# A change to a kernel

A Trainium2 kernel in raw Bass for eight cores. Each change is traced through the code before it is run; then its result is given, and at the end why.

## The inputs

From the reference program:

~~~python
D_MODEL = 2048
BATCH = 8
SEQ = 2048
DEPTH = 1
MEM_LEN = 256
NORM_EPS = 1e-6
MIX_WIDTH = D_MODEL
POOL_WIDTH = MIX_WIDTH // 2
POOL_WINDOWS = (2, 4, 8, 16)
POOL_GROUP = POOL_WIDTH // len(POOL_WINDOWS)
RWKV_WIDTH = MIX_WIDTH - POOL_WIDTH
RWKV_HEAD = 64
RWKV_HEADS = RWKV_WIDTH // RWKV_HEAD
GN_EPS = 64e-5
DECAY_LORA = max(32, int(round(1.8 * RWKV_WIDTH ** 0.5 / 32)) * 32)
AAA_LORA = max(32, int(round(1.8 * RWKV_WIDTH ** 0.5 / 32)) * 32)
GATE_LORA = max(32, int(round(0.6 * RWKV_WIDTH ** 0.8 / 32)) * 32)
SHIFT_COLS = 3 * RWKV_WIDTH + DECAY_LORA + AAA_LORA + GATE_LORA
IN_COLS = POOL_WIDTH + SHIFT_COLS
XATTN_HEADS = 4
XATTN_HEAD_DIM = D_MODEL // XATTN_HEADS
MOE_GROUPS = 4
MOE_EXPERTS_PER_GROUP = 4
MOE_EXPERTS = MOE_GROUPS * MOE_EXPERTS_PER_GROUP
MOE_TOPK = 2
MOE_FF = D_MODEL // 4
kernel_name = "hybrid_pool_rwkv7_memxattn_hmoe"
def setup_inputs(seed: int = 0) -> dict:
    key = jax.random.key(seed)
    ks = iter(jax.random.split(key, 40))
    f32 = jnp.float32
    L, D, C = DEPTH, D_MODEL, RWKV_WIDTH
    def nrm(shape, scale):
        return jax.random.normal(next(ks), shape, f32) * scale
    def gain(shape, base=1.0):
        return base + 0.02 * jax.random.normal(next(ks), shape, f32)
    def unif(shape, lo, hi):
        return jax.random.uniform(next(ks), shape, f32, lo, hi)
    return {
        'x': nrm((BATCH, SEQ, D), 1.0),
        'mem': nrm((BATCH, MEM_LEN, D), 1.0),
        'norm_mix_g': gain((L, D)),
        'w_in': nrm((L, D, IN_COLS), D ** -0.5),
        'pool_w': nrm((L, len(POOL_WINDOWS), POOL_GROUP, POOL_GROUP), POOL_GROUP ** -0.5),
        'pool_scale': gain((L, POOL_WIDTH)),
        'rwkv_mu': unif((L, SHIFT_COLS), 0.0, 1.0),
        'rwkv_w0': unif((L, C), -6.5, -1.5),
        'rwkv_w2': nrm((L, DECAY_LORA, C), 0.5 * DECAY_LORA ** -0.5),
        'rwkv_a0': nrm((L, C), 0.1),
        'rwkv_a2': nrm((L, AAA_LORA, C), AAA_LORA ** -0.5),
        'rwkv_g2': nrm((L, GATE_LORA, C), GATE_LORA ** -0.5),
        'rwkv_k_k': gain((L, C), 0.85),
        'rwkv_k_a': gain((L, C)),
        'rwkv_r_k': nrm((L, RWKV_HEADS, RWKV_HEAD), 0.1),
        'rwkv_ln_w': gain((L, C)),
        'rwkv_ln_b': nrm((L, C), 0.02),
        'w_out': nrm((L, MIX_WIDTH, D), MIX_WIDTH ** -0.5),
        'norm_xattn_g': gain((L, D)),
        'norm_mem_g': gain((L, D)),
        'xattn_w_q': nrm((L, D, D), D ** -0.5),
        'xattn_w_kv': nrm((L, D, 2 * D), D ** -0.5),
        'xattn_w_o': nrm((L, D, D), D ** -0.5),
        'norm_ffn_g': gain((L, D)),
        'moe_w_group': nrm((L, D, MOE_GROUPS), D ** -0.5),
        'moe_b_group': nrm((L, MOE_GROUPS), 0.01),
        'moe_w_expert': nrm((L, D, MOE_EXPERTS), D ** -0.5),
        'moe_b_expert': nrm((L, MOE_EXPERTS), 0.01),
        'moe_w_gate': nrm((L, MOE_EXPERTS, D, MOE_FF), D ** -0.5),
        'moe_w_up': nrm((L, MOE_EXPERTS, D, MOE_FF), D ** -0.5),
        'moe_w_down': nrm((L, MOE_EXPERTS, MOE_FF, D), MOE_FF ** -0.5),
        'norm_final_g': gain((D,)),
    }
~~~

## The kernel

This version passes the check below. Parts that the changes do not touch are left out, as marked.

~~~python
import heapq
import numpy as np
import concourse.bass as bass
import concourse.mybir as mybir
from concourse.bass_utils import run_bass_kernel_spmd
from contextlib import ExitStack
F32 = mybir.dt.float32
BF16 = mybir.dt.bfloat16
I32 = mybir.dt.int32
AF = mybir.ActivationFunctionType
ALU = mybir.AluOpType
AX = mybir.AxisListType
IOA = bass.IndirectOffsetOnAxis
D = 2048
# ... lines 15 to 17 left out
CDEC = float(np.exp(-0.5))
WORDS = 53140
# ... lines 20 to 42 left out
    def next(self):
        b = self.b[self.i % len(self.b)]
        self.i += 1
        return b.fresh()
# ... lines 47 to 51 left out
class Sched:
    ENG = ("pe", "act", "dve", "pool", "sp")
    def __init__(self, nc, es, pre="", nslots=None):
# ... lines 55 to 58 left out
        self.slots = {e: [es.enter_context(nc.semaphore(f"{pre}d_{e}{i}")) for i in range(n)] for e, n in nslots.items()}
        self.ops = []
        self.regions = []
    def op(self, eng, fn, dur, R=(), W=(), P=(), tbl=None, nbytes=0, after=(), bias=0.0, mode=None):
        o = Op()
        o.eng, o.fn, o.dur, o.tbl, o.bytes, o.bias, o.mode = eng, fn, dur, tbl, nbytes, bias, mode
# ... lines 65 to 89 left out
    def mm(self, items, R=(), W=(), P=(), pre=None, **kw):
# ... lines 91 to 121 left out
        for items, R in steps:
# ... lines 123 to 129 left out
    def act(self, out, in_, func, R=(), W=(), P=(), **kw):
        n = fsz(in_)
        dur = (192 + 0.758 * n) if in_.space == "PSUM" else (203 + 0.833 * n)
        for v in kw.values():
            if not isinstance(v, float):
                dur += 60
        return self.op("act", lambda e: e.activation(out=out, in_=in_, func=func, **kw), dur, R, W, P, tbl=TBL.get(func))
    def tt(self, out, a, b, op, R=(), W=(), P=(), eng="dve", after=()):
        n = fsz(out)
        ps = "PSUM" in (a.space, b.space)
        fast = out.dtype == BF16 and a.dtype == BF16 and b.dtype == BF16
        dur = self._dve(n, ps, fast) * (1.6 if eng == "pool" else 1)
        return self.op(eng, lambda e: e.tensor_tensor(out=out, in0=a, in1=b, op=op), dur, R, W, P, after=after)
    def stt(self, out, a, s, b, op0, op1, R=(), W=(), P=(), eng="dve"):
        n = fsz(out)
        dur = self._dve(n, "PSUM" in (a.space, b.space), False) * (1.6 if eng == "pool" else 1)
        return self.op(eng, lambda e: e.scalar_tensor_tensor(out=out, in0=a, scalar=s, in1=b, op0=op0, op1=op1), dur, R, W, P)
# ... lines 147 to 154 left out
    def cp(self, out, a, R=(), W=(), P=(), eng="dve"):
# ... lines 156 to 160 left out
    def red(self, out, a, op, R=(), W=(), P=()):
        return self.op("dve", lambda e: e.tensor_reduce(out=out, in_=a, axis=AX.X, op=op), 60 + 1.23 * fsz(a), R, W, P)
    def memset(self, out, v, W=(), P=(), eng="dve"):
        return self.op(eng, lambda e: e.memset(out, v), 60 + 0.5 * fsz(out), (), W, P)
    def dma(self, eng, out, in_, R=(), W=(), P=(), **kw):
        n = 1
        for s in out.shape:
            n *= s
        nb = n * sum(4 if a.dtype == F32 else 2 for a in (out, in_) if a.space == "DRAM")
        extra = {k: kw.pop(k) for k in list(kw) if k not in ("after", "bias")}
        return self.op(eng, lambda e: e.dma_start(out=out, in_=in_, **extra), 550.0 if eng == "pool" else 60.0, R, W, P, nbytes=nb, **kw)
# ... lines 172 to 178 left out
    def part(self, off, n):
        b = self.alloc(off, n)
        b.a = self.big[:, off:off + n]
        return b
# ... lines 183 to 271 left out
    def emit(self):
# ... lines 273 to 278 left out
        for o in order:
# ... lines 280 to 319 left out
            if not isinstance(r, list):
# ... lines 321 to 324 left out
        self.final = [(self.sem[e], cnt[e]) for e in self.ENG if cnt[e]] + [(s, v) for s, v, _ in slot_n.values()]
        self.ops = []
    def all_sems(self):
        return list(self.sem.values()) + [s for v in self.slots.values() for s in v]
# ... lines 329 to 332 left out
class Al:
    def __init__(self, S, big, start, end):
        self.S, self.big, self.top, self.end = S, big, start, end
    def _b(self, w):
        b = self.S.alloc(self.top, w)
        a = self.big[:, self.top:self.top + w]
        self.top += w
        assert self.top <= self.end, (self.top, self.end)
        return b, a
    def f32(self, n):
        b, a = self._b(n)
        b.a = a
        return b
    def bf16(self, n):
        b, a = self._b((n + 1) // 2)
        b.a = a.bitcast(BF16)[:, 0:n]
        return b
    def f32s(self, k, n):
        return Ring([self.f32(n) for _ in range(k)])
    def bf16s(self, k, n):
        return Ring([self.bf16(n) for _ in range(k)])
def r3(ap, a):
    return ap.rearrange("p (a b) -> p a b", a=a)
# ... lines 356 to 361 stand in the diff
NCST = 932
QT = 512
YB = 2
HS = [slice(0, 64), slice(64, 128)]
def bc(ap, shape, dim):
    return ap.unsqueeze(dim).to_broadcast(shape)
def build(stop=99, fallback=True):
    nc = bass.Bass("TRN2", target_bir_lowering=False)
    def din(name, shape):
        return nc.dram_tensor(name, list(shape), F32, kind="ExternalInput").ap()
    def dint(name, shape, dt=BF16):
        return nc.dram_tensor(name, list(shape), dt, kind="Internal").ap()
    x = din("x", [T, D])
    mem = din("mem", [256, D])
    w_rkv = din("w_rkv", [24, 128, 2048])
    w_pl = din("w_pl", [8, 128, 2048])
    w_lo = din("w_lo", [128, 16 * 288])
# ... lines 379 to 382 left out
    w_out = din("w_out", [D, D])
    w_qT = din("w_qT", [D, D])
    w_kv = din("w_kv", [32, 128, 2048])
    w_o = din("w_o", [D, D])
# ... lines 387 to 389 left out
    wu_l = din("wu_l", [16, 4, 128, 2048])
    wd_l = din("wd_l", [16, 4, 128, 2048])
    gB = din("gB", [4, 128, D])
    gcol = din("gcol", [128, 64])
    pvd = din("pv", [128, NPV])
# ... lines 395 to 401 stand in the diff
    vod = dint("vod", [128, 8, D])
    wec = [dint(n, [16, 4, 128, 2112])[:, :, :, 0:2048] for n in ("wgc", "wuc", "wdc")]
    wel = (wg_l, wu_l, wd_l)
    with ExitStack() as es:
        S = Sched(nc, es)
# ... lines 407 to 413 stand in the diff
        mSI, mL = al.bf16(128), al.bf16(64)
        rmask = al.bf16(QT)
# ... lines 416 to 427 stand in the diff
        ld(identb, "ident", 128, "pool")
        S.dma("sp", pv.a[:, 0:NPV], pvd, P=[pv])
        ld(blk1, "blk1", 128)
        ld(cent, "cent", 64, "pool")
        ld(i64b, "i64", 64, "pool")
        ld(mSI, "mSI", 128, "pool")
        ld(mL, "mL", 64, "pool")
# ... lines 435 to 448 stand in the diff
        pvR.w = pv.p[0]
        S.ts(pvs("nmu", 27), pv.a[:, PV["mu_rkv"]:PV["mu_rkv"] + 27], -1.0, ALU.mult, 1.0, ALU.add, R=[pvR], P=[pv])
        S.ts(pvs("nw0", 16), pv.a[:, PV["w0"]:PV["w0"] + 16], -1.0, ALU.mult, R=[pvR], P=[pv])
        S.ts(pvs("omka", 8), pvs("k_a", 8), -1.0, ALU.mult, 1.0, ALU.add, R=[pvR], P=[pv])
        for nm, v in (("one", 1.0), ("tiny", 1e-24), ("epsg", 64e-5), ("epsn", 1e-6)):
            S.memset(pvs(nm, 1), v, P=[pv])
        def pvc(name, j=0):
            c = PV[name] + j
            return pv.a[:, c:c + 1]
        m = Al(S, big, CONST_W, WORDS)
# ... lines 459 to 465 stand in the diff
        stg = m.bf16s(2, 512)
# ... lines 467 to 473 stand in the diff
        pooled = m.bf16s(3, QT)
        lo1r, sg1r, sg2r = m.bf16s(2, QT), m.bf16s(2, QT), m.bf16s(2, QT)
        lw, lv, g2a, g2b = m.bf16(1024), m.bf16(1024), m.bf16(1024), m.bf16(1024)
        shb, pbb = m.f32(32), m.f32(128)
        shq, pbq = [Buf() for _ in range(27)], [Buf() for _ in range(8)]
# ... lines 479 to 482 left out
        a_ = Al(S, big, WORDS - 3 * D, WORDS)
        first = [a_.f32(D) for _ in range(3)]
# ... lines 485 to 493 left out
        def rstd_from(st):
            S.act(st.a[:, 1:2], st.a[:, 0:1], AF.Ln, R=[st, pv], P=[st], scale=1.0 / D, bias=pvc("epsn"))
            return S.act(st.a[:, 2:3], st.a[:, 1:2], AF.Exp, R=[st], P=[st], scale=-0.5)
        def evac(dst, ps, R, W=(), P=()):
# ... lines 498 to 501 left out
        def transposes(srcs, dst3, R, W=(), P=(), ring=None):
# ... lines 503 to 506 left out
        def norm_tile(src, xt, g0, dst3, dbuf):
            xt.fresh()
            st = sts.next()
            S.dma("sp", xt.a, src, W=[xt])
            S.act(dst3, r3(xt.a, 16), AF.Square, R=[xt], P=[st, dbuf], accum_out=st.a[:, 0:1])
            jk = S.ops[-1]
            rstd_from(st)
            S.act(xt.a, xt.a, AF.Copy, R=[xt, st], W=[xt], scale=st.a[:, 2:3])
            for q in range(4):
                b = pr.next()
                S.mm([(b.a[:, j * 128:(j + 1) * 128], xt.a[:, (q * 4 + j) * 128:(q * 4 + j + 1) * 128], identf.a, True, True, dict(is_transpose=True)) for j in range(4)], R=[xt, identf], W=[b])
                S.tt(dst3[:, q * 4:q * 4 + 4], r3(b.a, 4), bc(gc.a[:, g0 + q * 4:g0 + q * 4 + 4], [128, 4, 128], 2), ALU.mult, R=[b, gc], P=[dbuf], after=[jk])
        hn = {}
        def st_norm(i):
# ... lines 521 to 527 stand in the diff
        S.memset(g2b.a, 0.0, W=[g2b])
        for b_ in sg2r.b:
            S.memset(b_.a, 0.0, W=[b_])
        S.memset(shb.a, 0.0, W=shq)
        S.memset(pbb.a, 0.0, W=pbq)
        S.dma("pool", lw.a[0:64, :], w2, P=[lw])
        S.dma("pool", lv.a[64:128, :], a2, P=[lv])
        S.dma("pool", g2a.a, g2[0:128, :], W=[g2a])
# ... lines 536 to 542 stand in the diff
        GLr = [m.f32s(3, 8) for _ in range(8)]
        Zc, Sc = [m.f32(64) for _ in range(8)], [m.bf16(64) for _ in range(8)]
        bonr = m.f32s(2, QT)
        NBr, KBr = m.bf16s(2, 1024), m.bf16s(2, 1024)
        TVr, TBr, TKr = [m.bf16s(2, QT) for _ in range(3)]
        TTr = m.bf16s(1, QT)
        Wp = m.bf16s(2, 1024)
        Np = m.bf16s(2, QT)
        Zr, Sb = m.f32s(2, 64), m.bf16s(4, 64)
        ysq = m.f32(QT)
        mixr = m.bf16s(3, QT)
        M_TOP = m.top
        def proj(wb, n, tq):
            b = pr.next()
            hnT = r3(hn[tq].a, 16)
# ... lines 558 to 569 stand in the diff
            S.stt(z.a[0:n, :], b.a[0:n, :], nmu, q.a[0:n, 0:QT], ALU.mult, ALU.add, R=[b, q, pv], W=[z])
            S.cp(c, q.a[0:n, QT:QT + 1], R=[q], W=[shq[j]])
        def wload(src):
# ... lines 573 to 579 stand in the diff
            lo1, sg1, sg2 = lo1q[tq], sg1q[tq], sg2q[tq]
# ... lines 581 to 587 stand in the diff
                if bi == 0:
                    S.act(lo1.a[64:128, :], z.a[64:128, :], AF.Copy, R=[z], P=[lo1])
                    S.act(z.a[0:64, :], z.a[0:64, :], AF.Exp, R=[z], W=[z], scale=-2.0)
                    S.act(z.a[0:64, :], z.a[0:64, :], AF.Ln, R=[z, pv], W=[z], bias=pvc("one")[0:64])
                    S.act(z.a[0:64, :], z.a[0:64, :], AF.Exp, R=[z], W=[z], scale=-1.0)
                    S.ts(lo1.a[0:64, :], z.a[0:64, :], 2.0, ALU.mult, -1.0, ALU.add, R=[z], P=[lo1])
                else:
                    dst = (sg1, sg2)[bi - 1]
                    S.act(z.a[0:n, :], z.a[0:n, :], AF.Exp, R=[z], W=[z], scale=-1.0)
                    S.act(z.a[0:n, :], z.a[0:n, :], AF.Ln, R=[z, pv], W=[z], bias=pvc("one")[0:n])
                    S.act(dst.a[0:n, :], z.a[0:n, :], AF.Exp, R=[z], W=[dst], scale=-1.0)
        def pool_piece(k, st_):
            tq, r = k
            gi, cc = divmod(r, 2)
            w = (2, 4, 8, 16)[gi]
            st_ = st_.setdefault(tq, {})
            if cc == 0:
                st_["pw"] = pwr.next()
                S.dma("pool", r3(st_["pw"].a, 2), pool_w[gi].rearrange("(c p) d -> p c d", p=128), W=[st_["pw"]])
            if tq % 2 == 0:
                pws[r] = wload(w_pl[r])
            b = proj(pws[r], 128, tq)
# ... lines 610 to 612 left out
            S.act(p.a[:, 16:16 + QT], b.a, AF.Copy, R=[b], P=[p])
            S.cp(pc, p.a[:, QT:QT + 16], R=[p], W=[pbq[r]])
            src, sh, n = p, 1, 0
            while sh < w:
                dst = (pta, ptb)[n % 2]
                lo = 2 * sh - 1
                S.tt(dst.a[:, lo:16 + QT], src.a[:, lo:16 + QT], src.a[:, lo - sh:16 + QT - sh], ALU.add, R=[src], W=[dst])
                src, sh, n = dst, sh * 2, n + 1
            po = pooled.next()
            S.stt(po.a, src.a[:, 16:16 + QT], 1.0 / w, p.a[:, 16:16 + QT], ALU.mult, ALU.subtract, R=[src, p], W=[po])
            if tq == 0:
                o = (pta, ptb)[n % 2]
                S.tt(o.a[:, 0:16], src.a[:, 16:32], rcnt.a[:, gi * 16:(gi + 1) * 16], ALU.mult, R=[src, rcnt], W=[o])
                S.tt(po.a[:, 0:16], o.a[:, 0:16], p.a[:, 16:32], ALU.subtract, R=[o, p], W=[po])
            st_.setdefault("po", {})[cc] = po
            if cc == 1:
                pw3 = r3(st_["pw"].a, 2)
                for db in range(2):
                    b = pr.next()
                    S.mm([(b.a, pw3[:, c, db * 128:(db + 1) * 128], st_["po"][c].a, c == 0, c == 1) for c in range(2)],
# ... lines 633 to 640 stand in the diff
        units = [dict(hp=h, q=q) for q, h in order]
        uw = {}
        marks = []
        def st_proj(u):
            U = units[u]
            hp, q = U["hp"], U["q"]
            if q % 2 == 0:
                uw[hp] = [wload(w_rkv[t * 8 + hp]) for t in (1, 0, 2)]
            for i, t in enumerate((1, 0, 2)):
                b = proj(uw[hp][i], 128, q)
                z = zr[t].next()
                shifted(b, 128, t, t * 8 + hp, pvc("mu_rkv", t * 8 + hp), pvc("nmu", t * 8 + hp), z)
                U["rkv"[t]] = z
        def st_prep(u):
            U = units[u]
            hp, q = U["hp"], U["q"]
            cs = slice(hp * 128, (hp + 1) * 128)
            k, r, v = U["k"], U["r"], U["v"]
            for t, lx, bias in ((tS, lw, "nw0"), (tA, lv, "na0")):
                b = pr.next()
                S.mm([(b.a, lx.a[:, cs], lo1q[q].a, True, True)], R=[lx, lo1q[q]], W=[b])
                S.act(t.a, b.a, AF.Exp, R=[b, pv], W=[t], scale=-1.0, bias=pvc(bias, hp))
                S.act(t.a, t.a, AF.Ln, R=[t, pv], W=[t], bias=pvc("one"))
                S.act(t.a, t.a, AF.Exp, R=[t], W=[t], scale=-1.0)
            S.op("dve", lambda e: e.tensor_tensor_scan(out=tC.a, data0=rmask.a, data1=tS.a, initial=0.0, op0=ALU.mult, op1=ALU.add), 1260.0,
                 R=[rmask, tS], W=[tC])
            S.act(tQ.a, k.a, AF.Square, R=[k, pv], W=[tQ], scale=pvc("k_k", hp))
            b = pr.next()
# ... lines 669 to 687 stand in the diff
            S.stt(tS.a, r.a, pvc("r_k", hp), tX.a, ALU.mult, ALU.mult, R=[r, tX, pv], W=[tS])
            b = pr.next()
            S.mm([(b.a, blk1.a, tS.a, True, True)], R=[blk1, tS], W=[b])
            bon = bonr.next()
            S.tt(bon.a, b.a, v.a, ALU.mult, R=[b, v], W=[bon])
# ... lines 693 to 695 left out
        def st_solve(u):
            U = units[u]
            AR, BK, vb = U["AR"], U["BK"], U["vb"]
            A3, B3, V3 = r3(AR.a, 8), r3(BK.a, 8), r3(vb.a, 8)
            NB, KB = NBr.next(), KBr.next()
# ... lines 701 to 703 left out
            S.mm(quad(lambda h, c: Q8[HS[h], c, :], lambda h, c: A3[HS[h], c, 0:64], lambda h, c: B3[HS[h], c, 0:64], 64), R=[AR, BK], W=[s1])
            S.tt(r3(N0.a, 8), Q8, bc(mL.a, [128, 8, 64], 1), ALU.mult, R=[s1, mL], W=[N0])
            S.mm(quad(lambda h, c: P8[HS[h], c, :], lambda h, c: B3[HS[h], c, 0:64], lambda h, c: A3[HS[h], c, :], 128), R=[AR, BK], W=[pair])
            S.tt(r3(NB.a, 8), P8, mb, ALU.mult, R=[pair, mSI], W=[NB])
            S.mm(quad(lambda h, c: P8[HS[h], c, :], lambda h, c: B3[HS[h], c, 64:128], lambda h, c: A3[HS[h], c, :], 128), R=[AR, BK], W=[pair])
            S.tt(r3(KB.a, 8), P8, mb, ALU.mult, R=[pair, mSI], W=[KB])
            tr = []
            for ring, src, idm in ((TVr, lambda h, c: V3[HS[h], c, :], cent), (TBr, lambda h, c: B3[HS[h], c, 0:64], i64b), (TKr, lambda h, c: B3[HS[h], c, 64:128], i64b)):
                t = ring.next()
                S.mm(quad(lambda h, c: Q8[HS[h], c, :], src, lambda h, c: idm.a[HS[h], :], 64), R=[BK, vb, idm], W=[s1])
# ... lines 714 to 755 left out
        def st_chain(u):
            U = units[u]
            A3, N3, K3, V3, B3, C3 = [r3(U[n].a, 8) for n in ("AR", "NB", "KB", "TV", "TB", "TK")]
            AR, NB, KB, TV, TB, TK, GL = [U[n] for n in ("AR", "NB", "KB", "TV", "TB", "TK", "GL")]
            Y3 = r3(bky.a, 8)
            bky.fresh()
            hp, chain = U["hp"], chains[U["hp"]]
            ys_ = []
            for c in range(8):
# ... lines 765 to 769 left out
                if Sp is not None:
                    it += [(cza[HS[h], :], A3[HS[h], c, 0:64], Sp.a[HS[h], :], False, True) for h in range(2)]
                S.mm(it, R=[KB, TV, TB, TK, AR] + ([Sp] if Sp else []), P=[bkc])
                Z = Zr.next() if c < 7 else Zc[hp].fresh()
                if Sp is None:
                    S.cp(Z.a, cza, R=[bkc], W=[Z])
                else:
                    S.stt(Z.a, chain["Z"].a, chain["G"][0], cza, ALU.mult, ALU.add, R=[chain["Z"], chain["G"][1], bkc], W=[Z])
                ys_.append((c, Sp))
                if c % YB == YB - 1:
                    it = []
                    for c_, Sq in ys_:
                        g = []
                        for h in range(2):
                            y = Y3[HS[h], c_, :]
                            if Sq is not None:
                                g.append((y, Sq.a[HS[h], :], A3[HS[h], c_, 64:128], True, False))
# ... lines 787 to 789 left out
                    S.mm(it, R=[AR, NB, KB, TV] + [Sq for _, Sq in ys_ if Sq], P=[bky])
                    ys_ = []
                marks.append(S.ops[-1])
                Sn = Sb.next() if c < 7 else Sc[hp].fresh()
                S.act(Sn.a, Z.a, AF.Copy, R=[Z, GL], W=[Sn], scale=GL.a[:, c:c + 1])
                chain.update(S=Sn, Z=Z, G=(GL.a[:, c:c + 1], GL))
        def st_y(u):
            U = units[u]
            hp, q = U["hp"], U["q"]
            cs = slice(hp * 128, (hp + 1) * 128)
# ... lines 800 to 802 left out
            S.act(ysq.a, b.a, AF.Ln, R=[b, pv], W=[ysq], scale=1.0 / 64, bias=pvc("epsg"))
            S.act(ysq.a, ysq.a, AF.Exp, R=[ysq], W=[ysq], scale=-0.5)
            S.tt(ysq.a, bky.a, ysq.a, ALU.mult, R=[bky, ysq], W=[ysq])
            S.stt(ysq.a, ysq.a, pvc("ln_w", hp), U["bon"].a, ALU.mult, ALU.add, R=[ysq, U["bon"], pv], W=[ysq])
            b = pr.next()
            S.mm([(b.a, g2a.a[:, cs], sg1q[q].a, True, False), (b.a, g2b.a[:, cs], sg2q[q].a, False, True)],
# ... lines 809 to 815 stand in the diff
        ejobs = [(wec[k][e][c], wel[k][e][c], wed[k][e][c]) for e in range(16) for c in range(4) for k in range(3)]
        ejobs = [j for n, j in enumerate(ejobs) if (n + 1) * ERC // 48 > n * ERC // 48]
        qkq, voq = [Buf() for _ in range(4)], [Buf() for _ in range(4)]
        mT3 = r3(memT.a, 16)
        def cpiece(src):
            w = cw.next()
            S.dma("pool", w.a, src, W=[w])
            return w
        def spill(b, dst, dq, gain=None):
            s_ = stg.next()
            if gain is None:
                evac(s_.a, b.a, R=[b], W=[s_])
            else:
                S.tt(r3(s_.a, 2), r3(b.a, 2), bc(gain, [128, 2, 256], 2), ALU.mult, R=[b, gc], W=[s_])
# ... lines 830 to 836 stand in the diff
                for t in range(2):
                    KV = KVr.next()
                    kv.append(KV)
                    for jp in range(2):
                        b = pr.next()
                        steps = []
                        for i in range(2):
                            for g in range(4):
                                w = cpiece(w_kv[t * 16 + h * 4 + jp * 2 + i][:, g * 512:(g + 1) * 512])
                                w3 = r3(w.a, 4)
                                steps.append(([(b.a[:, i * 256:(i + 1) * 256], w3[:, k, :], mT3[:, g * 4 + k, :], g + k == 0, g * 4 + k == 15) for k in range(4)], [w, memT]))
# ... lines 848 to 851 left out
                for c4 in range(4):
                    ws = [cpiece(w_qT[(h * 4 + i) * 128:(h * 4 + i + 1) * 128, c4 * 512:(c4 + 1) * 512]) for i in range(4)]
                    for cp_ in range(0, 4, 2):
                        b = pr.next()
                        for c in (cp_, cp_ + 1):
                            o_ = b.a[:, (c - cp_) * 256:(c - cp_ + 1) * 256]
                            S.mm([(o_, ws[i].a[:, c * 128:(c + 1) * 128], K3[:, i, :], i == 0, i == 3) for i in range(4)], R=ws + [kv[0]], P=[b])
# ... lines 859 to 861 left out
                for db in range(4):
                    ws = [cpiece(w_o[(h * 4 + i) * 128:(h * 4 + i + 1) * 128, db * 512:(db + 1) * 512]) for i in range(4)]
                    for mc in range(2):
                        b = pr.next()
                        S.mm([(b.a, V3[:, i, mc * 128:(mc + 1) * 128], ws[i].a, i == 0, i == 3) for i in range(4)], R=ws + [kv[1]], W=[b])
                        spill(b, vod[:, h * 2 + mc, db * 512:(db + 1) * 512], voq[h])
                        yield mc == 0
        if stop >= 2:
# ... lines 870 to 875 stand in the diff
                    st_proj(u)
                if 2 <= u:
                    st_chain(u - 2)
                    st_y(u - 2)
                if 1 <= u <= 32:
                    st_solve(u - 1)
                if u < 32:
# ... lines 883 to 886 left out
                    if u in (0, 15, 17):
                        while held:
                            held = next(cg, None)
                            done += 1
                        st_lora({0: 1, 15: 2, 17: 3}[u])
                    if u == 0:
                        for f_ in first:
                            s_, e_, _ = next(r for r in S.regions if r[2] is f_)
                            for s0, e0, o_ in S.regions:
                                if s0 < e_ and s_ < e0 and o_ is not f_:
# ... lines 897 to 919 stand in the diff
                S.alias(b_, subs)
            hT = d_.bf16(D)
            E32, Eb, ET = d_.f32(1024), d_.bf16(1024), d_.bf16(1024)
            h2T = d_.f32(16 * 128)
# ... lines 924 to 929 stand in the diff
            LG = d_.f32s(2, 4 * 20)
            rsd = d_.f32s(2, 4)
            rt = d_.f32(608)
            Fi, Fr = d_.f32(4 * 48), d_.f32(4 * 72)
            ohr = d_.f32(512)
            selb = d_.bf16(4 * 24)
            w_r3 = w_r.rearrange("p (k n) -> p k n", k=16)
            S.memset(wrg.a, 0.0, W=[wrg])
            S.dma("sp", wrg3[:, :, 0:20], w_r3, R=[wrg], W=[wrg])
            S.tt(wrg3[:, :, 0:20], wrg3[:, :, 0:20], bc(gc.a[:, 16:32], [128, 16, 20], 2), ALU.mult, R=[wrg, gc], W=[wrg])
            S.dma("sp", brt.a, b_r.to_broadcast([128, 20]), W=[brt])
            S.memset(run.a, 0.0, W=[run])
            dps = Ring(bank)
            for b_ in bank[0:3] + bank[6:8]:
                b_.r += pair.users()
            S.memset(tab.a, 0.0, W=[tab])
            S.memset(tabi.a, 0.0, W=[tabi])
            h2d = [Buf() for _ in range(16)]
            gatd = Buf()
            rv = {}
            def routing(bt, lgb, rsb):
# ... lines 951 to 1020 left out
                for j in range(4):
                    o_ = b.a[:, j * 24:(j + 1) * 24]
                    S.mm([(o_, LTb.a, sb3[:, j, :], True, j == 0)] + [(o_, onesb.a, sb3[:, i, :], False, i == j - 1) for i in range(j)],
                         R=[LTb, onesb, selb], P=[b])
                S.mm([(b.a[:, 96:120], onesb.a, sb3[:, i, :], i == 0, i == 3) for i in range(4)], R=[onesb, selb], P=[b])
                S.tt(pw_, r3(b.a[:, 0:96], 4), bc(run.a, [128, 4, 24], 1), ALU.add, [b, run], [rnk])
                S.tt(run.a, b.a[:, 96:120], run.a, ALU.add, [b, run], [run])
                S.tt(A(tmp), pw_, sel3, ALU.mult, [rnk, sel], [tmp])
                S.red(rk.a, A(tmp), ALU.add, [tmp], [rk])
                S.tt(r3(ohr.a[:, 0:512], 4), bc(iota.a, [128, 4, 128], 1), b3(rk.a, 128), ALU.is_equal, [iota, rk], [ohr])
                S.ts(tok.a, i20.a[:, 0:4], float(bt * 512), ALU.add, iop.a[:, 0:1], ALU.add, R=[i20, iop], W=[tok])
# ... lines 1032 to 1036 left out
                for dst, f_, n in ((tabi, Fi, 48), (tab, Fr, 72)):
# ... lines 1038 to 1041 left out
            def recast(o):
                nj[0] += 1
                while (nj[1] - len(ejobs)) * 120 < nj[0] * nj[1] and ejobs:
                    d_, s_, bs = ejobs.pop(0)
                    S.dma("pool", d_, s_, P=[bs], after=[o])
            tl = {}
            def d_load(tt):
                hb, hq = hbs[tt % 4]
# ... lines 1050 to 1057 stand in the diff
                hb, hq, mxb, st = tl[tt]
                m3 = r3(mxb.a, 16)
                for db in dbs:
                    b = dps.next()
                    ds_ = slice(db * 512, (db + 1) * 512)
                    S.group([([(b.a, m3[:, kc, :], wo3[kc][:, ds_], kc == 0, kc == 15) for kc in range(8 * g, 8 * g + 8)], [mxb] + wok[8 * g:8 * g + 8])
                             for g in range(2)], b)
                    S.tt(hb[:, ds_], b.a, hb[:, ds_], ALU.add, R=[b, hq[db]], W=[hq[db]])
# ... lines 1066 to 1072 left out
            def d_norm(tt):
                hb, hq, mxb, st = tl[tt]
                S.act(mxb.a, hb, AF.Square, R=hq, W=[mxb], P=[st], accum_out=st.a[:, 0:1])
                rstd_from(st)
                tposes(hb, hq, r3(hT.a, 16), hT.fresh())
            def d_scores(tt):
# ... lines 1079 to 1081 left out
                for half in range(2):
                    b = dps.next()
                    S.mm([(b.a, hT3[:, kc, :], QK4[half][:, :, kc, :], kc == 0, kc == 15) for kc in range(16)], R=[hT] + QKh[half * 2:half * 2 + 2], W=[b])
                    for i in range(2):
                        h = half * 2 + i
                        S.act(E32.a[:, h * 256:(h + 1) * 256], b.a[:, i * 256:(i + 1) * 256], AF.Exp, R=[b, st], P=[E32, st], scale=st.a[:, 2:3],
# ... lines 1088 to 1091 left out
            def d_mem(tt):
                hb, hq, mxb, st = tl[tt]
                ET3 = r3(ET.a, 8)
                transposes([Eb.a[:, k * 128:(k + 1) * 128] for k in range(8)], ET3, [Eb], P=[ET.fresh()], ring=dps)
                for db in range(4):
# ... lines 1097 to 1102 left out
            def d_route(tt):
                hb, hq, mxb, st = tl[tt]
# ... lines 1105 to 1146 left out
        if stop >= 5:
# ... lines 1148 to 1151 left out
            ti = tabi.a.rearrange("p (b f) -> p b f", b=24)
            tb = tab.a.rearrange("p (b f) -> p b f", b=24)
            S.ts(idf.a, ti[:, :, 1], -1e6, ALU.mult, 1e6, ALU.add, R=[tabi], W=[idf])
            S.tt(idf.a, idf.a, ti[:, :, 0], ALU.add, R=[idf, tabi], W=[idf])
            S.cp(idx.a, idf.a, R=[idf], W=[idx])
            S.red(flg.a, run.a, ALU.max, R=[run], W=[flg])
            S.ts(flg.a, flg.a, 128.0, ALU.is_gt, R=[flg], W=[flg])
            S.cp(flgi.a, flg.a, R=[flg], W=[flgi])
            r6 = r3(run.a, 4)
            n4 = r3(nmx.a, 4)
            S.red(n4[:, :, 0], r6[:, :, 0:3], ALU.max, R=[run], P=[nmx])
            for i, (a, b, c) in ((1, (0, 3, 4)), (2, (1, 3, 5)), (3, (2, 4, 5))):
                S.tt(n4[:, :, i], r6[:, :, a], r6[:, :, b], ALU.max, R=[run], P=[nmx])
                S.tt(n4[:, :, i], n4[:, :, i], r6[:, :, c], ALU.max, R=[run, nmx], P=[nmx])
            S.ts(nmi.a, nmx.a, 128.0, ALU.min, 1.0, ALU.max, R=[nmx], W=[nmi])
            shp = Buf()
            def shapes(e):
                regs = [es.enter_context(e.register(f"nm{i}")) for i in range(16)]
                one, w128, three = [es.enter_context(e.register(n)) for n in ("c1", "c128", "c3")]
                e.load(regs, nmi.a[0:1, :])
                for rg, v in ((one, 1), (w128, 128), (three, 3)):
                    e.reg_mov(rg, v)
                for i in range(0, 16, 4):
                    e.move_shape([e.shape_register(j) for j in range(i, i + 4)], [[(one, regs[j]), (w128, three), (one, one), (one, one)] for j in range(i, i + 4)])
            wxr = Ring([S.part(o_, 1024) for o_ in WP[:12]])
            for b_ in wxr.b:
# ... lines 1178 to 1184 stand in the diff
            hidr = e_.bf16s(2, 4 * 384)
            sbr = e_.bf16s(2, 384)
            ys = [(e_.f32(D), [Buf() for _ in range(4)]) for _ in range(8)]
            for b_, subs in ys:
                S.alias(b_, subs)
            S.dma("sp", gF.a, gB[3], W=[gF])
            S.dma("sp", gL.a, gB[2], W=[gL])
            eps_, gps_ = Ring(bank[0:6]), Ring(bank[6:8])
            outd = [Buf() for _ in range(24)]
            bk, XE = {}, {}
            yfree = list(range(8))
# ... lines 1196 to 1202 left out
            def gather_ops(b):
                g, i = divmod(b, 6)
# ... lines 1205 to 1208 left out
                S.op("pool", lambda e: e.indirect_dma_start(out=y.a, out_offset=None, in_=h2_s, in_offset=IOA(ap=idx.a[:, b:b + 1], axis=0),
                                                            bounds_check=BCV, oob_is_err=False), 1000.0, R=[idx] + h2d, W=yq, nbytes=1 << 20)
                for q in range(4):
                    c = slice(q * 512, (q + 1) * 512)
                    S.stt(xn.a[:, c], y.a[:, c], tb[:, b, 2:3], gF.a[:, c], ALU.mult, ALU.mult, R=[yq[q], tab, gF], W=[xnq[q]])
# ... lines 1214 to 1246 left out
            for e in range(16):
# ... lines 1248 to 1254 left out
                for ffc in range(4):
                    pg, pu = eps_.next(), eps_.next()
                    for k, pp in ((0, pg), (1, pu)):
                        w = piece(k, e, ffc)
                        w3 = r3(w.a, 16)
# ... lines 1260 to 1265 left out
                ws = {}
                for db, j in [(db, j) for db in range(4) for j in range(3)] if e < 15 else [(db, j) for j in range(3) for db in range(4)]:
# ... lines 1268 to 1270 left out
                    w3 = r3(w.a, 4)
                    ds_ = slice(db * 512, (db + 1) * 512)
                    y, yq, _ = bk[b]
# ... lines 1274 to 1286 left out
        if stop >= 5 and fallback:
            fv = nc.values_load(flgi.a[0:1, 0:1], min_val=0, max_val=1, skip_runtime_bounds_check_because="a comparison gives 0 or 1")
            with nc.If(fv > 0):
                with nc.Fori(0, NTT) as it:
# ... lines 1291 to 1309 left out
                    for e in range(16):
                        ws = []
# ... lines 1312 to 1345 left out
def host_consts(inp):
# ... lines 1347 to 1352 left out
    for k, src, n in (("pool_scale", "pool_scale", 8), ("w0", "rwkv_w0", 8), ("a0", "rwkv_a0", 8), ("k_k", "rwkv_k_k", 8), ("k_a", "rwkv_k_a", 8),
                      ("ln_w", "rwkv_ln_w", 8), ("ln_b", "rwkv_ln_b", 8), ("r_k", "rwkv_r_k", 8)):
        pvh[:, PV[k]:PV[k] + n] = col(np.asarray(inp[src][0]).reshape(-1), n)
# ... lines 1356 to 1359 left out
    cst = np.zeros((128, NCST), f)
    p = np.arange(128)
    s = p % 64
    t64 = np.arange(64)
    cst[:, 0:128] = np.eye(128, dtype=f)
# ... lines 1365 to 1370 left out
    tt = np.arange(16)
    for gi, w in enumerate((2, 4, 8, 16)):
        cst[:, 576 + gi * 16:592 + gi * 16] = (1.0 / np.minimum(tt + 1, w)).astype(f)[None, :]
# ... lines 1374 to 1376 left out
    cst[:, 900:904] = 128.0 * np.arange(4)
    for c in range(20):
        cst[c::32, 912 + c] = 1.0
    rm = np.ones((128, QT), f)
    rm[:, ::64] = 0.0
    w_r = np.concatenate([inp["moe_w_group"][0], inp["moe_w_expert"][0]], 1).astype(f)
    b_r = np.concatenate([inp["moe_b_group"][0], inp["moe_b_expert"][0]])[None, :].astype(f)
    gcol = np.concatenate([col(inp[n][0], 16) for n in ("norm_xattn_g", "norm_ffn_g", "norm_mix_g", "norm_mem_g")], 1)
    return dict(gB=gBh, pv=pvh, cst=cst, rmask=rm, gcol=gcol, w_r=w_r.reshape(16, 128, 20).transpose(1, 0, 2).reshape(128, 320), b_r=b_r)
def make_in_maps(inp, cores):
    c = host_consts(inp)
    f = np.float32
    w_in = np.asarray(inp["w_in"][0], f)
    def blocks(w):
# ... lines 1391 to 1397 stand in the diff
        wu_l=np.asarray(inp["moe_w_up"][0], f).reshape(16, 16, 128, 4, 128).transpose(0, 3, 2, 1, 4).reshape(16, 4, 128, 2048),
        wd_l=np.asarray(inp["moe_w_down"][0], f).reshape(16, 4, 128, 4, 512).transpose(0, 3, 2, 1, 4).reshape(16, 4, 128, 2048), **c)
    shared = {k: np.ascontiguousarray(np.asarray(v, f)) for k, v in shared.items()}
    maps = []
    for b in cores:
        mp = dict(shared)
        mp["x"] = np.ascontiguousarray(inp["x"][b])
        mp["mem"] = np.ascontiguousarray(inp["mem"][b])
        maps.append(mp)
    return maps
def kernel(**inputs):
    inp = {k: np.asarray(v) for k, v in inputs.items()}
    nc = build()
    maps = make_in_maps(inp, list(range(8)))
    res = run_bass_kernel_spmd(nc, maps, core_ids=list(range(8)))
    return np.stack([np.asarray(r["out"]) for r in res.results], 0).astype(np.float32)
~~~

## The check

Each version is built for the chip and then run in the instruction-level simulator with its race detector on. The run must end, and the outputs must be finite and agree with the reference within bounds. A version can fail by a data race, a semaphore race, a deadlock, NaN or inf, wrong values, a read of memory that it has not written, or a refusal by the build. The simulator fills memory that was never written with NaN and refuses most reads of bytes that still belong to an earlier tile.

## Change 1, to the kernel above

~~~diff
--- before.py
+++ after.py
@@ -356,6 +356,7 @@
 PV = dict(pool_scale=0, mu_rkv=8, mu_lo=32, w0=35, a0=43, k_k=51, k_a=59, ln_w=67, ln_b=75, r_k=83, nmu=91, nw0=118, na0=126, omka=134, one=142, tiny=143, epsg=144, epsn=145, cneg=146)
 EXM, ERC = 18, 36
 GBIAS = -30000.0
+CR = (3.04, 3.04, 13, 19, 3.04)
 NPV = 91
 NPVT = 148
 CST = dict(ident=0, blk1=128, mSI=256, mL=384, i64=448, cent=512, rcnt=576, LT=640, iota=768, iop=896, i20=900, sm4=912)
@@ -395,7 +396,7 @@
     cst = din("cst", [128, NCST])
     rmask_d = din("rmask", [128, QT])
     out = nc.dram_tensor("out", [T, D], F32, kind="ExternalOutput").ap()
-    mixd = dint("mixd", [4, 128, 16, QT])
+    mixd = dint("mixd", [16, 128, 16, 128])
     h2_s = dint("h2_s", [T, D], F32)
     gat_s = dint("gat_s", [T, 16], F32)
     qkd = dint("qkd", [128, 4, 16, 256])
@@ -407,7 +408,7 @@
         big = S.big = es.enter_context(nc.sbuf_tensor("big", [128, WORDS], F32))[:]
         psum = es.enter_context(nc.psum_tensor("ps", [128, 4096], F32))[:]
         bank = [Buf(psum[:, i * 512:(i + 1) * 512]) for i in range(8)]
-        CONST_W = 1544
+        CONST_W = 1223
         al = Al(S, big, 0, CONST_W)
         identf, blk1 = al.f32(128), al.f32(128)
         identb, i64b, cent = al.bf16(128), al.bf16(64), al.bf16(64)
@@ -416,12 +417,9 @@
         rcnt = al.f32(64)
         pv = al.f32(NPVT)
         gc = al.f32(64)
-        LTb, onesb = al.bf16(128), al.bf16(128)
-        iota, iop, i20, sm4 = al.f32(128), al.f32(1), al.f32(4), al.f32(20)
-        run, tab, tabi, idf, idx, flg, flgi = al.f32(24), al.f32(72), al.f32(48), al.f32(24), al.f32(24), al.f32(1), al.f32(1)
-        nmx, nmi = al.f32(16), al.f32(16)
-        nmi.a = nmi.a.bitcast(I32)
-        idx.a, flgi.a = idx.a.bitcast(I32), flgi.a.bitcast(I32)
+        run, tab, tabi, idx, flg, flgi = al.f32(24), al.f32(72), al.f32(48), al.f32(24), al.f32(1), al.f32(1)
+        nmi = al.f32(16)
+        idx.a, flgi.a, nmi.a = [b_.a.bitcast(I32) for b_ in (idx, flgi, nmi)]
         sst2 = al.f32s(3, 8)
         def ld(b, key, n, eng="sp"):
             S.dma(eng, b.a, cst[:, CST[key]:CST[key] + n], W=[b], **({"allow_slow_non_contiguous": True} if n == 1 else {}))
@@ -435,14 +433,8 @@
         S.dma("pool", rmask.a, rmask_d, W=[rmask])
         ld(rcnt, "rcnt", 64)
         ld(identf, "ident", 128)
-        ld(LTb, "LT", 128, "pool")
-        ld(iota, "iota", 128)
-        ld(iop, "iop", 1)
-        ld(i20, "i20", 4)
-        ld(sm4, "sm4", 20)
         S.dma("sp", gc.a, gcol, W=[gc])
         S.ts(gc.a[:, 0:16], gc.a[:, 0:16], float(512 ** -0.5), ALU.mult, R=[gc], W=[gc])
-        S.memset(onesb.a, 1.0, W=[onesb])
         def pvs(name, n):
             return pv.a[:, PV[name]:PV[name] + n]
         pvR = Buf()
@@ -459,7 +451,7 @@
         HN_OFF = m.top
         hnr = m.bf16s(2, 16 * QT)
         AC_OFF = m.top
-        xt1 = m.f32(D)
+        xts = [m.f32(D) for _ in range(2)]
         memT = m.bf16(16 * 256)
         KVr = m.bf16s(2, 4 * 256)
         cw = m.bf16s(8, 512)
@@ -467,7 +459,7 @@
         WR_OFF = m.top
         wring = m.bf16s(8, 2048)
         pwr = m.bf16s(2, 512)
-        qsh = [m.f32(513) for _ in range(3)]
+        qsh = m.f32s(2, 513)
         zr = [m.f32s(2, QT) for _ in range(3)]
         pb_ = m.f32(16 + QT)
         pta, ptb = m.f32(16 + QT), m.f32(16 + QT)
@@ -521,7 +513,7 @@
             q = i // 4
             if i % 4 == 0:
                 hn[q] = hnr.next()
-            xt = first[i % 4] if i < 8 and i % 4 < 3 else xt1
+            xt = first[i % 4] if i < 8 and i % 4 < 3 else xts[i % 2]
             norm_tile(x[i * 128:(i + 1) * 128, :], xt, 32, r3(hn[q].a, 16)[:, :, (i % 4) * 128:(i % 4 + 1) * 128], hn[q])
         S.memset(lw.a[64:128, :], 0.0, P=[lw])
         S.memset(lv.a[0:64, :], 0.0, P=[lv])
@@ -536,7 +528,7 @@
         S.dma("pool", g2b.a[0:32, :], g2[128:160, :], R=[g2b], W=[g2b])
         for i in range(4):
             st_norm(i)
-        tS, tA, tC, tP, tN, tK, tX, tQ = [m.f32(QT) if i != 4 else m.f32(8 * 65) for i in range(8)]
+        tS, tA, tC, tN, tX, tQ = [m.f32(QT) if i != 3 else m.f32(8 * 65) for i in range(6)]
         ARr = m.bf16s(3, 1024)
         BKr = m.bf16s(2, 1024)
         vbr = m.bf16s(2, QT)
@@ -558,12 +550,12 @@
             steps = []
             for g in range(4):
                 w, o_ = (wb[g], 0) if isinstance(wb, list) else (wb, 4 * g)
-                w3 = r3(w.a, 4 if isinstance(wb, list) else 16)
+                w3 = r3(w.a[:, 0:4 * n], 4) if isinstance(wb, list) else r3(w.a, 16)
                 steps.append(([(b.a[0:n, :], w3[:, o_ + k, 0:n], hnT[:, 4 * g + k, :], g + k == 0, 4 * g + k == 15) for k in range(4)], [w, hn[tq]]))
             S.group(steps, b)
             return b
         def shifted(b, n, typ, j, mu, nmu, z):
-            q = qsh[typ]
+            q = qsh.next()
             c = shb.a[0:n, j:j + 1]
             S.cp(q.a[0:n, 0:1], c, R=[shq[j]], W=[q])
             S.act(q.a[0:n, 1:QT + 1], b.a[0:n, :], AF.Copy, R=[b, pv], P=[q], scale=mu)
@@ -573,7 +565,6 @@
             w = wring.next()
             S.dma("pool", w.a, src, W=[w])
             return w
-        wl3 = w_lo.rearrange("p (k n) -> p k n", k=16)
         lo1q, sg1q, sg2q = {}, {}, {}
         def st_lora(tq):
             lo1q[tq], sg1q[tq], sg2q[tq] = lo1r.next(), sg1r.next(), sg2r.b[tq % 2]
@@ -581,7 +572,7 @@
             for bi, (c0, n) in enumerate(((0, 128), (128, 128), (256, 32))):
                 ws = [cw.next() for _ in range(4)]
                 for g in range(4):
-                    S.dma("pool", r3(ws[g].a, 4)[:, :, 0:n], wl3[:, 4 * g:4 * g + 4, c0:c0 + n], W=[ws[g]])
+                    S.dma("pool", ws[g].a[:, 0:4 * n], w_lo[:, 16 * c0 + 4 * g * n:16 * c0 + 4 * (g + 1) * n], W=[ws[g]])
                 b = proj(ws, n, tq)
                 z = zr[bi].next()
                 shifted(b, n, bi, 24 + bi, pv.a[0:n, PV["mu_lo"] + bi:PV["mu_lo"] + bi + 1], pv.a[0:n, PV["nmu"] + 24 + bi:PV["nmu"] + 25 + bi], z)
@@ -633,8 +624,10 @@
                          R=[st_["pw"], st_["po"][0], st_["po"][1]], W=[b])
                     mx = mixr.next()
                     S.act(mx.a, b.a, AF.Copy, R=[b, pv], W=[mx], scale=pvc("pool_scale", gi * 2 + db))
-                    S.dma("sp", mixd[tq][:, gi * 2 + db, :], mx.a, R=[mx], P=[mixq[tq]])
+                    S.dma("sp", mixs(tq, gi * 2 + db), r3(mx.a, 4), R=[mx], P=[mixq[tq]])
         mixq = [Buf() for _ in range(4)]
+        def mixs(q, j):
+            return mixd[4 * q:4 * q + 4, :, j, :].rearrange("t p c -> p t c")
         pst, pws = {}, {}
         order = [(q, h) for h in range(6) for q in (0, 1)] + [(0, 6), (0, 7), (1, 6), (1, 7), (2, 0), (2, 1), (3, 0), (3, 1)]
         order += [(q, h) for h in range(2, 6) for q in (2, 3)] + [(2, 6), (2, 7), (3, 6), (3, 7)]
@@ -669,19 +662,19 @@
             S.mm([(b.a, blk1.a, tQ.a, True, True)], R=[blk1, tQ], W=[b])
             S.act(tQ.a, b.a, AF.Ln, R=[b, pv], W=[tQ], bias=pvc("tiny"))
             S.act(tQ.a, tQ.a, AF.Exp, R=[tQ], W=[tQ], scale=-0.5)
-            S.stt(tK.a, k.a, pvc("k_k", hp), tQ.a, ALU.mult, ALU.mult, R=[k, tQ, pv], W=[tK])
+            S.stt(tQ.a, k.a, pvc("k_k", hp), tQ.a, ALU.mult, ALU.mult, R=[k, tQ, pv], W=[tQ])
             S.act(tX.a, tA.a, AF.Identity, R=[tA, pv], W=[tX], scale=pvc("k_a", hp), bias=pvc("omka", hp))
-            S.act(tP.a, tC.a, AF.Exp, R=[tC], W=[tP], scale=CDEC)
             n3 = r3(tN.a, 8)
             S.act(n3[:, :, 1:65], r3(tC.a, 8), AF.Exp, R=[tC], P=[tN], scale=-CDEC)
+            S.act(tC.a, tC.a, AF.Exp, R=[tC], W=[tC], scale=CDEC)
             S.tt(tX.a, tX.a, k.a, ALU.mult, R=[tX, k], W=[tX])
-            S.tt(tA.a, tA.a, tK.a, ALU.mult, R=[tA, tK], W=[tA])
+            S.tt(tA.a, tA.a, tQ.a, ALU.mult, R=[tA, tQ], W=[tA])
             AR, BK, vb, GL = ARr.next(), BKr.next(), vbr.next(), GLr[hp].next()
             U.update(AR=AR, BK=BK, vb=vb, GL=GL)
             A3, B3 = r3(AR.a, 8), r3(BK.a, 8)
-            S.stt(A3[:, :, 0:64], r3(tK.a, 8), -1.0, n3[:, :, 0:64], ALU.mult, ALU.mult, R=[tK, tN], P=[AR])
-            S.tt(B3[:, :, 0:64], r3(tA.a, 8), r3(tP.a, 8), ALU.mult, R=[tA, tP], P=[BK])
-            S.tt(B3[:, :, 64:128], r3(tX.a, 8), r3(tP.a, 8), ALU.mult, R=[tX, tP], P=[BK])
+            S.stt(A3[:, :, 0:64], r3(tQ.a, 8), -1.0, n3[:, :, 0:64], ALU.mult, ALU.mult, R=[tQ, tN], P=[AR])
+            S.tt(B3[:, :, 0:64], r3(tA.a, 8), r3(tC.a, 8), ALU.mult, R=[tA, tC], P=[BK])
+            S.tt(B3[:, :, 64:128], r3(tX.a, 8), r3(tC.a, 8), ALU.mult, R=[tX, tC], P=[BK])
             S.tt(A3[:, :, 64:128], r3(r.a, 8), n3[:, :, 1:65], ALU.mult, R=[r, tN], P=[AR])
             S.cp(GL.a, n3[:, :, 64], R=[tN], W=[GL])
             S.act(vb.a, v.a, AF.Copy, R=[v], W=[vb])
@@ -809,7 +802,7 @@
                  R=[g2a, g2b, sg1q[q], sg2q[q]], W=[b])
             mx = mixr.next()
             S.stt(mx.a, ysq.a, pvc("ln_b", hp), b.a, ALU.add, ALU.mult, R=[ysq, b, pv], W=[mx])
-            S.dma("sp", mixd[q][:, 8 + hp, :], mx.a, R=[mx], P=[mixq[q]])
+            S.dma("sp", mixs(q, 8 + hp), r3(mx.a, 4), R=[mx], P=[mixq[q]])
         n3 = r3(tN.a, 8)
         S.memset(n3[:, :, 0:1], 1.0, P=[tN])
         wed = [[[Buf() for _ in range(4)] for _ in range(16)] for _ in range(3)]
@@ -830,7 +823,7 @@
             S.dma("sp", dst, s_.a if gain is None else r3(s_.a, 2), R=[s_], P=[dq])
         def c_steps():
             for i in range(2):
-                norm_tile(mem[i * 128:(i + 1) * 128, :], xt1, 48, mT3[:, :, i * 128:(i + 1) * 128], memT)
+                norm_tile(mem[i * 128:(i + 1) * 128, :], xts[i], 48, mT3[:, :, i * 128:(i + 1) * 128], memT)
                 yield
             for h in range(4):
                 kv = []
@@ -870,6 +863,8 @@
             st_lora(0)
             cg = c_steps()
             NS = 82
+            rate = [CR[0] if u < CR[2] else CR[1] if u < CR[3] else CR[4] for u in range(34)]
+            cgoal = [sum(rate[1:u + 1]) for u in range(34)]
             done, held = 0, False
             for u in range(32 + 2):
                 if u < 32:
@@ -897,23 +892,23 @@
                                     assert o_.w is None and not o_.p
                                     o_.r += f_.users()
                     if stop >= 3:
-                        while done < NS and done * 27 < NS * u:
+                        while done < NS and done < cgoal[u]:
                             held = next(cg, None)
                             done += 1
         for ji, (d_, s_, bs) in enumerate(ejobs[:EXM * 4]):
             S.dma("pool", d_, s_, P=[bs], after=[marks[ji * 232 // (EXM * 4)]])
         ejobs = ejobs[EXM * 4:]
         if stop >= 4:
-            WP = [HN_OFF + i * 1024 for i in range(4)] + [AC_OFF + i * 1024 for i in range(7)] + [WR_OFF + i * 1024 for i in range(5)]
+            WP = [HN_OFF + i * 1024 for i in range(4)] + [AC_OFF + i * 1024 for i in range(9)] + [WR_OFF + i * 1024 for i in range(3)]
             wok = [S.part(o_, 1024) for o_ in WP]
             wo3 = [b_.a.bitcast(BF16) for b_ in wok]
-            QKh = [S.part(o_, 2048) for o_ in (HN_OFF + 4096, HN_OFF + 6144, WR_OFF + 5120, WR_OFF + 7168)]
-            QK4 = [big[:, o_:o_ + 4096].bitcast(BF16).rearrange("p (h c m) -> p h c m", h=2, c=16) for o_ in (HN_OFF + 4096, WR_OFF + 5120)]
-            VOh = [S.part(WR_OFF + 9216 + 2048 * h, 2048) for h in range(4)]
-            VO3 = r3(big[:, WR_OFF + 9216:WR_OFF + 17408].bitcast(BF16), 8)
+            QKh = [S.part(o_, 2048) for o_ in (HN_OFF + 4096, HN_OFF + 6144, WR_OFF + 3072, WR_OFF + 5120)]
+            QK4 = [big[:, o_:o_ + 4096].bitcast(BF16).rearrange("p (h c m) -> p h c m", h=2, c=16) for o_ in (HN_OFF + 4096, WR_OFF + 3072)]
+            VOh = [S.part(WR_OFF + 7168 + 2048 * h, 2048) for h in range(4)]
+            VO3 = r3(big[:, WR_OFF + 7168:WR_OFF + 15360].bitcast(BF16), 8)
             for i in range(16):
                 S.dma("pool", wo3[i], w_out[i * 128:(i + 1) * 128, :], W=[wok[i]])
-            d_ = Al(S, big, WR_OFF + 17408, WORDS)
+            d_ = Al(S, big, WR_OFF + 15360, WORDS)
             mxr = d_.bf16s(2, 16 * 128)
             hbs = [(d_.f32(D), [Buf() for _ in range(4)]) for _ in range(4)]
             for b_, subs in hbs:
@@ -924,6 +919,16 @@
             wrg = d_.f32(16 * 32)
             wrg3 = r3(wrg.a, 16)
             brt = d_.f32(20)
+            iota = d_.f32(128)
+            LTb, onesb = d_.bf16(128), d_.bf16(128)
+            iop, i20, sm4 = d_.f32(1), d_.f32(4), d_.f32(20)
+            nmx, idf = d_.f32(16), d_.f32(24)
+            ld(iota, "iota", 128)
+            ld(LTb, "LT", 128, "pool")
+            ld(iop, "iop", 1)
+            ld(i20, "i20", 4)
+            ld(sm4, "sm4", 20)
+            S.memset(onesb.a, 1.0, W=[onesb])
             L4 = d_.f32(128)
             gbr = d_.f32s(2, 64)
             sst = d_.f32s(4, 16)
@@ -1050,8 +1055,7 @@
                 for b_ in hq:
                     b_.fresh()
                 mxb, st = mxr.next(), sst.next()
-                q_, o_ = divmod(tt * 128, QT)
-                S.dma("sp", r3(mxb.a, 16), mixd[q_][:, :, o_:o_ + 128], R=[mixq[q_]], W=[mxb])
+                S.dma("sp", mxb.a, mixd[tt].rearrange("p k c -> p (k c)"), R=[mixq[tt // 4]], W=[mxb])
                 S.dma("sp", hb.a, x[tt * 128:(tt + 1) * 128, :], W=hq)
                 tl[tt] = (hb.a, hq, mxb, st)
             def d_out(tt, dbs):
@@ -1178,7 +1182,7 @@
                 b_.a = b_.a.bitcast(BF16)
             g_ = Al(S, big, HN_OFF + 4096, AC_OFF)
             gL, gF = g_.f32(D), g_.f32(D)
-            e_ = Al(S, big, WR_OFF + 1024, WORDS)
+            e_ = Al(S, big, AC_OFF + 8192, WORDS)
             XEr = Ring([e_.bf16(16 * 384) for _ in range(5)])
             xn, xnq = e_.bf16(D), [Buf() for _ in range(4)]
             S.alias(xn, xnq)
@@ -1391,7 +1395,7 @@
         n = w.shape[1] // 128
         return w.reshape(16, 128, n, 128).transpose(2, 1, 0, 3).reshape(n, 128, 2048)
     shared = dict(
-        w_pl=blocks(w_in[:, 0:1024]), w_rkv=blocks(w_in[:, 1024:4096]), w_lo=w_in[:, 4096:4384].reshape(16, 128, 288).transpose(1, 0, 2).reshape(128, 16 * 288),
+        w_pl=blocks(w_in[:, 0:1024]), w_rkv=blocks(w_in[:, 1024:4096]), w_lo=np.concatenate([w_in[:, a:a + n].reshape(16, 128, n).transpose(1, 0, 2).reshape(128, 16 * n) for a, n in ((4096, 128), (4224, 128), (4352, 32))], 1),
         pool_w=inp["pool_w"][0], w2=inp["rwkv_w2"][0], a2=inp["rwkv_a2"][0], g2=inp["rwkv_g2"][0],
         w_out=inp["w_out"][0], w_qT=np.asarray(inp["xattn_w_q"][0]).T, w_kv=blocks(np.asarray(inp["xattn_w_kv"][0], f)), w_o=inp["xattn_w_o"][0],
         wg_l=np.asarray(inp["moe_w_gate"][0], f).reshape(16, 16, 128, 4, 128).transpose(0, 3, 2, 1, 4).reshape(16, 4, 128, 2048),
~~~

### Trace

1. Hunks in order.
   - `CR` is added.
   - `mixd` becomes `[16,128,16,128]`.
   - `CONST_W` goes from 1544 to 1223. `LTb, onesb, iota, iop, i20, sm4, nmx, idf` leave the constants, and so do their loads.
   - `xt1` becomes `xts` (two tiles). `qsh` becomes a ring of 2. `st_norm` picks `xts[i % 2]`.
   - The temporaries drop `tP, tK`.
   - `proj` and `st_lora` use a packed `w_lo`.
   - Mix stores go through `mixs`. `st_prep` reuses `tQ` and `tC`.
   - `c_steps` is paced by `cgoal`.
   - `WP`, `QKh`, `VOh`, `d_` and `e_` move. The routing constants are allocated and loaded in `d_`.
   - `d_load` reads `mixd[tt]`. The host packs `w_lo` by block.

2. Constant space, in words. `identf, blk1` 256; `identb, i64b, cent` 128 (384); `mSI, mL` 96 (480); `rmask` 256 (736); `rcnt` 64 (800); `pv` 148 (948); `gc` 64 (1012); `run` through `flgi` 24+72+48+24+1+1=170 (1182); `nmi` 16 (1198); `sst2` 24 (1222). This is at most 1223, one word (4 bytes) spare. The same sum for the old code gives 1543 of 1544, so no hidden constant is missing.

3. Main area. `HN_OFF`=1223 and `AC_OFF`=9415. `xts` reaches 13511, `memT` 15559, `KVr` 16583, `cw` 18631, `stg` 19143=`WR_OFF`.
   - `wring` reaches 27335, `pwr` 27847, `qsh` (1026) 28873, `zr` 31945, `pb_, pta, ptb` 33529, `pooled` 34297.
   - The lora rings reach 35833, `lw..g2b` 37881, `shb, pbb` 38041, `sts` (4*8) 38073, the six temporaries (5*512+520) 41153.
   - `ARr` reaches 42689, `BKr` 43713, `vbr` 44225, `GLr` 44417, `Zc, Sc` 45185, `bonr` 46209, `NBr, KBr` 48257, `TVr..` 49793, `TTr` 50049, `Wp` 51073, `Np` 51585, `Zr, Sb` 51841, `ysq` 52353, `mixr` 53121.
   - The limit is 53140, so 19 words (76 bytes) remain. Lines 479 to 482, with `sts`, are left out; the old total by the same sum is 52931, so a further unseen allocation above 19 words would fail, and nothing printed needs one.

4. Does `first` (46996 to 53140) now meet something written early? The first overlapping region is `NBr` slot 1 (46721 to 47233), then the later solve and chain buffers. Their writers are `st_solve` from u=1, `st_chain` and `st_y` from u=2, and for `mixr` also `pool_piece`, which overlapped in the old layout too (old `mixr` 52163 to 52931). The u=0 loop adds `f_.users()` to every overlapping region, whatever its address. `bonr` ends at 46209, outside.

5. Norm tiles. i=0,1,2 use `first`, i=3 `xts[1]`, i=4,5,6 `first`, i=7 `xts[1]`, i=8 `xts[0]`, i=15 `xts[1]`. Each goes through `xt.fresh()` and `W=[xt]`. The memory tiles take `xts[0]` and `xts[1]`, traced through the same buffers, so later users carry the edges.

6. `qsh` ring. Call one takes slot 0, call two slot 1, call three slot 0 again. Could the third call overwrite data still needed? Within `shifted`, `S.cp(... W=[q])`, the activation `P=[q]`, the `stt` and the carry copy all finish their tracing before return. No slot is held across calls, and `next()` gives `b.fresh()`. The carry lives in `shb` by j, so type sharing loses nothing.

7. `st_prep`. `tQ` is first the inverse norm. `S.stt(tQ.a, k.a, ..., tQ.a ... R=[k, tQ, pv], W=[tQ])` is elementwise over identical addresses, so the overlap is exact. Readers are then `tA*tQ` and `A3 = -tQ*n3`.
   - `tC`: `n3[:, :, 1:65]` reads the cumulative sum with -CDEC before `S.act(tC.a, tC.a, Exp, scale=CDEC)` rewrites it. Both are ACT instructions with declared R/W. Is any raw `tC` needed afterwards? `B3` wants the positive exponential, exactly its new content. The next scan writes with `W=[tC]`, behind both DVE readers.
   - `tN` is index 3, and the 520-word size test is `i != 3`, so `r3(tN.a, 8)` is [128,8,65]. Column 0 keeps its memset of 1.0.

8. `w_lo`. The host block (a,n) stores column k*n+c, at offsets 0, 2048, 4096, total 4608=16*288. For g=3, n=32, c0=256: device columns 4096+384 to 4096+512 hold k=12..15. `r3(w.a[:, 0:4 * n], 4)` is [128,4,32], and k indexes 0..3 since `o_`=0. For n=128, 4n=512 fills the `cw` slot. The F32 to BF16 cast is issued from GpSimd; the Trainium skill's DMA page, "DMA: Bandwidth & Descriptors", ties cast to SWDGE, which is satisfied.

9. `mixd`. `mixs(q,j)` is `[4,128,128]` turned to p,t,c = [128,4,128]. `r3(mx.a,4)` is [128,4,128], where t=column//128. For q=3, tiles 12..15 are written. The reader `mixd[tt]` is [128,16,128] flattened to 2048, equal to `mxb`. The dependency `mixq[tt // 4]` gives tt=0→0, 7→1, 15→3, matching the writers, all of which add P to `mixq[q]`. All 16 j are written (pool 0..7, heads 8..15).

10. Pacing. Every rate is 3.04, so `cgoal[27]`=82.08 and `done` reaches 82 there; the old form also ended at u=27. `cgoal[0]`=0. The `held` loops before `st_lora` are unchanged, so the four held `cw` slots are finished before four new ones are taken. The index u<34 is in range.

11. Phase D areas. `WP` has 4+9+3=16 entries; AC uses 9216 of 9728. WR uses 0..3072, `QKh` 3072..7168, `VOh` 7168..15360, `d_` from there (34503). In `d_`: `mxr` 36551, `hbs` 44743, `hT` 45767, `E32, Eb, ET` 47815, `h2T` 49863, `wrg` 50375, `brt` 50395, new constants 50716, `L4, gbr, sst` 51036, `LG, rsd` 51204, `rt` 51812, `Fi, Fr` 52292, `ohr` 52804, `selb` 52852. That is below 53140 by 288 words (1152 bytes).

12. Are the moved constants written before reading? The `ld` calls and `S.memset(onesb.a, ...)` stand at allocation, before `routing` runs, and routing lists `[LTb, onesb, selb]`, `[iota, rk]`, `[i20, iop]` in R. `idf` and `nmx` are written and read right after `if stop >= 5`, before `e_` is created; their results go to `idx` and `nmi`, which stay in the constants along with `run`, `tab`, `flgi`. Overlap edges come from the region list used for every allocator. Lines 1291 to 1345 (fallback) and parts of the expert code are left out; no printed line there names a moved buffer.

13. Phase E. `WP[:12]` is HN 4 plus AC 8, ending at AC+8192=17607. `e_` starts exactly there. `gL, gF` fill HN+4096..AC_OFF. No overlap with `wxr`, and `e_` gains room over the old start of 18440.

14. Weighing. No printed line yields a fault. The riskiest new accesses are the in-place `tC` exponential, closed by the preceding `tN` write and the `R=[tC], W=[tC]` lists, and the moved routing constants, closed by their `ld` and R lists. The residual risk lies in the 19 spare words and in unseen users of `iota`, `iop` or `sm4`. The forecast is that the version passes.

Verdict before the run: it passes the check (chance of passing: 87 in 100).

### Result

The version passed the check. It also gave the right result on a Trainium2 chip.

## Why change 1 passed

A near version failed with a data race:

~~~text
RaceCondition: Single-core race (core 0)
WRITE(big) without proper synchronization with prior op READ(big) which is PE_sequencer instruction #21896, but this WRITE is only synchronized with PE_sequencer instructions through #21894. The current op is SDMA packets on SWDGE queue 0 (qPoolDynamic) engines 0,1,2,3,4,5,6,7,8,9,10,11,12,13,14,15 (#565 on engine 0).
Prior Instruction I-27239 :  PE TensorLoad out=[R[PE_nm0], R[PE_nm1], R[PE_nm2], R[PE_nm3], R[PE_nm4], R[PE_nm5], R[PE_nm6], R[PE_nm7], R[PE_nm8], R[PE_nm9], R[PE_nm10], R[PE_nm11], R[PE_nm12], R[PE_nm13], R[PE_nm14], R[PE_nm15]] in=[dt.int32@big_set+50676:[[53140, 1], [1, 16]]] 
[cut]
~~~

From that version to this one:

~~~diff
--- before.py
+++ after.py
@@ -409,5 +409,5 @@
         psum = es.enter_context(nc.psum_tensor("ps", [128, 4096], F32))[:]
         bank = [Buf(psum[:, i * 512:(i + 1) * 512]) for i in range(8)]
-        CONST_W = 1207
+        CONST_W = 1223
         al = Al(S, big, 0, CONST_W)
         identf, blk1 = al.f32(128), al.f32(128)
@@ -419,5 +419,6 @@
         gc = al.f32(64)
         run, tab, tabi, idx, flg, flgi = al.f32(24), al.f32(72), al.f32(48), al.f32(24), al.f32(1), al.f32(1)
-        idx.a, flgi.a = idx.a.bitcast(I32), flgi.a.bitcast(I32)
+        nmi = al.f32(16)
+        idx.a, flgi.a, nmi.a = [b_.a.bitcast(I32) for b_ in (idx, flgi, nmi)]
         sst2 = al.f32s(3, 8)
         def ld(b, key, n, eng="sp"):
@@ -922,6 +923,5 @@
             LTb, onesb = d_.bf16(128), d_.bf16(128)
             iop, i20, sm4 = d_.f32(1), d_.f32(4), d_.f32(20)
-            nmx, nmi, idf = d_.f32(16), d_.f32(16), d_.f32(24)
-            nmi.a = nmi.a.bitcast(I32)
+            nmx, idf = d_.f32(16), d_.f32(24)
             ld(iota, "iota", 128)
             ld(LTb, "LT", 128, "pool")
~~~

The easiest place to break is `nmi`. It is read by `e.load(regs, nmi.a[0:1, :])` inside `shapes`, on the PE sequencer, close to where the expert phase reuses memory from `AC_OFF + 8192` to `WORDS`. This version allocates `nmi = al.f32(16)` among the constants, below word 1223, where no later tile is placed, so nothing overwrites it.

The near version allocated it in `d_`. With `CONST_W` 1207, `brt` ends at 50379. `iota`, `LTb`, `onesb`, `iop`, `i20`, `sm4` and `nmx` take it to 50676, exactly the offset in the message's TensorLoad (I-27239). There `e_` starts at 17591 and `ys[7]` covers 50231 to 52279. The racing write is on the Pool SWDGE queue, likely the `indirect_dma_start` gather into `y.a`. The message gives the offset of the read but not the written tile.

The message states the rule: the write was synchronized with PE sequencer instructions only through #21894, and the read is #21896. Why the ordering stopped short is not shown, because the call that passes `shapes`, the body of `alloc` and the scheduler's emit lines are left out. `nmx` and `idf` stay in `d_` safely: their printed readers are DVE operations with declared R lists, traced before `e_` is created.

The trace in hindsight. The forecast was right. Steps 2, 12 and 13 decided it: `nmi` lies in the constants and `e_` starts at 17607. The trace never looked at the sequencer load in `shapes`, and step 14 named the `tC` exponential and the routing constants as riskiest instead. 

Step 12's "Overlap edges come from the region list" rested on left-out lines, and the near run shows that such edges did not order this load. The pass settles the doubt about 19 spare words and unseen users of `iota`, `iop` and `sm4` for the check, and the separate chip run gave the right result.

To carry over. When constants are moved into memory that a later phase reuses, look for values that an engine's sequencer loads into registers, and keep them in memory that is never reused unless a printed wait orders the load before the overwrite.
